# A change to a kernel

A Trainium2 kernel in raw Bass. Each change is traced through the code before it is run; then its result is given, and at the end why.

## The inputs

From the reference program:

~~~python
D_MODEL = 1024
BATCH = 1
SEQ = 512
DEPTH = 1
CHUNK = 64
HEAD_DIM = 64
ROPE_THETA = 10000.0
EPS = 1e-6
MAX_POS_OFFSET = 4096
SWA_Q_HEADS = 8
SWA_KV_HEADS = 2
SWA_WINDOW = 128
SWA_WINDOW_CHUNKS = SWA_WINDOW // CHUNK
SWA_Q_W = SWA_Q_HEADS * HEAD_DIM
SWA_KV_W = SWA_KV_HEADS * HEAD_DIM
SB_HEADS = 8
SB_W = SB_HEADS * HEAD_DIM
SB_QBLOCK = 128
IN_SPLITS = (SWA_Q_W, SWA_KV_W, SWA_KV_W, SB_W, SB_W, SB_W, D_MODEL, D_MODEL)
IN_W = sum(IN_SPLITS)
PEER_HEADS = 8
PEER_NKEYS = 128
PEER_EXPERTS = PEER_NKEYS * PEER_NKEYS
PEER_TOPK = 16
PEER_DKEY = 256
PEER_HALF = PEER_DKEY // 2
PEER_TOKEN_BLOCK = 128
N_MOD = 6
kernel_name = 'hybrid_swa_stickbreak_peer_block'
_drawn_inputs = setup_inputs
def setup_inputs(seed: int = 0) -> dict:
    key = jax.random.key(seed)
    ks = jax.random.split(key, 18)
    f32 = jnp.float32
    D = D_MODEL
    x = jax.random.normal(ks[0], (BATCH, SEQ, D), f32)
    c = jax.random.normal(ks[1], (BATCH, D), f32)
    offs = jax.random.randint(ks[2], (BATCH, 1), 0, MAX_POS_OFFSET, dtype=jnp.int32)
    positions = offs + jnp.arange(SEQ, dtype=jnp.int32)[None, :]
    norm1_g = 1.0 + 0.02 * jax.random.normal(ks[3], (DEPTH, D), f32)
    norm2_g = 1.0 + 0.02 * jax.random.normal(ks[4], (DEPTH, D), f32)
    final_g = 1.0 + 0.02 * jax.random.normal(ks[5], (D,), f32)
    w_ada = jax.random.normal(ks[6], (DEPTH, D, N_MOD * D), f32) * D ** -0.5
    b_ada = 0.02 * jax.random.normal(ks[7], (DEPTH, N_MOD * D), f32)
    w_in = jax.random.normal(ks[8], (DEPTH, D, IN_W), f32) * D ** -0.5
    sinks = 0.5 * jax.random.normal(ks[9], (DEPTH, SWA_Q_HEADS), f32)
    w_up_swa = jax.random.normal(ks[10], (DEPTH, SWA_Q_W, D), f32) * SWA_Q_W ** -0.5
    w_up_sb = jax.random.normal(ks[11], (DEPTH, SB_W, D), f32) * SB_W ** -0.5
    w_out = jax.random.normal(ks[12], (DEPTH, D, D), f32) * D ** -0.5
    w_query = jax.random.normal(ks[13], (DEPTH, D, PEER_HEADS * PEER_DKEY), f32) * D ** -0.5
    sub_keys = jax.random.normal(ks[14], (DEPTH, PEER_HEADS, 2, PEER_NKEYS, PEER_HALF), f32) * PEER_HALF ** -0.5
    expert_u = jax.random.normal(ks[15], (DEPTH, PEER_EXPERTS, D), f32) * D ** -0.5
    expert_v = 0.5 * jax.random.normal(ks[16], (DEPTH, PEER_EXPERTS, D), f32)
    return {'x': x, 'c': c, 'positions': positions, 'norm1_g': norm1_g, 'norm2_g': norm2_g,
            'final_g': final_g, 'w_ada': w_ada, 'b_ada': b_ada, 'w_in': w_in, 'sinks': sinks,
            'w_up_swa': w_up_swa, 'w_up_sb': w_up_sb, 'w_out': w_out, 'w_query': w_query,
            'sub_keys': sub_keys, 'expert_u': expert_u, 'expert_v': expert_v}
def setup_inputs(seed=0):
    import zlib
    import numpy as np
    out = dict(_drawn_inputs(seed))
    spreads = {}
    factors = {'norm1_g': 3.198, 'final_g': 2.694, 'sinks': 64.0, 'norm2_g': 4.296}
    for name, (base, spread) in spreads.items():
        noise = np.random.default_rng([zlib.crc32(name.encode()), seed]).standard_normal(out[name].shape)
        drawn = base * np.exp(spread * noise) if base else spread * noise
        out[name] = __import__('jax').numpy.asarray(drawn.astype(out[name].dtype))
    for name, factor in factors.items():
        out[name] = (out[name] * factor).astype(out[name].dtype)
    return out
~~~

## The kernel

This version passes the check below. Parts that the changes do not touch are left out, as marked.

~~~python
from contextlib import ExitStack
import numpy as np
import concourse.bass as bass
from concourse import mybir
P = 128
T = 512
D = 1024
TT = T // P
DC = D // P
NMOD = 6
HD = 64
PAIRS = 4
HEADS = 8
# ... lines 14 to 20 stand in the diff
EPS = 1e-6
BIG = -1e30
LOWEST = -3.0e38
MAGIC = 12582912.0
TWO_PI = 2 * np.pi
C1 = 6.28125
C2 = float(np.float32(1935.0 * 2.0 ** -20))
C3 = float(TWO_PI - C1 - C2)
ALU = mybir.AluOpType
ACT = mybir.ActivationFunctionType
F32 = mybir.dt.float32
F32R = mybir.dt.float32r
# ... lines 33 to 40 stand in the diff
        self.engine, self.sem, self.n, self.at = engine, sem, 0, 0
    def __call__(self, instruction, apart=False):
        instruction.then_inc(self.sem, 1)
        self.n += 1
        if apart:
            self.wait_apart(self.sem, self.at + self.n)
        else:
            self.engine.wait_ge(self.sem, self.at + self.n)
    def wait_apart(self, sem, value):
        self.engine.wait_ge(sem, value)
        self.engine.memset(self.pad, 0.0)
    def enter(self, i, per_turn):
        self.before, self.per = self.n, per_turn
        self.at, self.n = i * per_turn + self.before, 0
    def leave(self, turns):
        assert self.n == self.per, (self.n, self.per)
        self.at, self.n = 0, self.before + turns * self.per
def row(a, i):
    return a[bass.ds(i, 1), :, :].rearrange("a p n -> p (a n)")
def build(nc, xT, small, consts, pos, w_ada, w_kava, w_pair, w_gate, w_up, w_out, w_qry, skT, euT, ev, outT):
    with ExitStack() as ctx:
        def sb(name, shape, dt=F32):
            return ctx.enter_context(nc.sbuf_tensor(name, shape, dt))
        def sem(name):
            return ctx.enter_context(nc.semaphore(name))
        ps = [ctx.enter_context(nc.psum_tensor(f"bank{n}", [P, 512], F32)) for n in range(8)]
        gelu_dram = nc.dram_tensor("gelu_scratch", (NK, P, T), F32, kind="Internal").ap()
        gates_dram = nc.dram_tensor("gates_scratch", (NK, P, T), F32, kind="Internal").ap()
        cst = sb("cst", [P, K_END])
# ... lines 70 to 79 left out
        ident = cst[:, K_ID:K_ID + P]
# ... lines 81 to 83 left out
        ARENA = 164 * 256
        arena_at = -(-nc.sbuf_base // 64) * 64
        arena = nc.alloc_sbuf_tensor_at("arena", [P, ARENA], F32, offset=arena_at)
        top = [0]
        def carve(*shape, split=None):
            n = int(np.prod(shape))
            if split:
                a = nc.alloc_sbuf_tensor_at(split, [P, n], F32R, offset=arena_at + 4 * top[0])[:]
            else:
                a = arena[:, top[0]:top[0] + n]
            top[0] += n
            assert top[0] <= ARENA, top[0]
            if len(shape) == 2:
                a = a.rearrange("p (a b) -> p a b", a=shape[0])
            if len(shape) == 3:
                a = a.rearrange("p (a b c) -> p a b c", a=shape[0], b=shape[1])
            return a
        ring = carve(4, 4096)
        front = top[0]
# ... lines 103 to 115 left out
        prob = carve(TT, 256)
        probT = carve(TT, 256)
        spl = carve(4, T)
        atB = carve(4, T)
# ... lines 120 to 126 stand in the diff
        ma = carve(2, T)
        mb = carve(2, T)
        merged = carve(DC, T)
        yA = arena[:, ARENA - 2 * PAIRS * T:ARENA - PAIRS * T].rearrange("p (a b) -> p a b", a=PAIRS)
        yB = arena[:, ARENA - PAIRS * T:ARENA].rearrange("p (a b) -> p a b", a=PAIRS)
        assert max(top[0], att_end) <= ARENA - 2 * PAIRS * T, (top[0], att_end)
        squares2 = yB[:, 2:4, :]
        top[0] = 0
        stages = (carve(NK, 64), carve(NK, 64))
# ... lines 136 to 156 left out
        top[0] = 0
        ute = carve(2, DC * P)
        gele = carve(2, T)
        assert top[0] <= 2 * 4096
        top[0] = top_k_at
# ... lines 162 to 164 left out
        top[0] = max(top[0], top_k_end)
        hs = carve(2 * DC, T, split="h_split").rearrange("p (s k) n -> p s k n", s=2)
        top[0] = 0
# ... lines 168 to 175 left out
        smalls_in, x_in, kava_in, pair_in, sk_in = map(sem, ("smalls_in", "x_in", "kava_in", "pair_in", "sk_in"))
        ring_in = [sem(f"ring_in{s}") for s in range(4)]
        ring_free = [sem(f"ring_free{s}") for s in range(4)]
        ada_ready, ada_summed = sem("ada_ready"), sem("ada_summed")
        hi_ready, h_split, u_hi, u_split, v_hi, v_split, a_split = map(sem, (
            "hi_ready", "h_split", "u_hi", "u_split", "v_hi", "v_split", "a_split"))
        cact_ready, mod_ready = sem("cact_ready"), sem("mod_ready")
        sq_ready, sq_summed, var_ready, root_ready, norm_part, h_ready = map(sem, (
            "sq_ready", "sq_summed", "var_ready", "root_ready", "norm_part", "h_ready"))
        dve_steps, act_steps = sem("dve_steps"), sem("act_steps")
        angle_ready, trig_ready = sem("angle_ready"), sem("trig_ready")
# ... lines 187 to 192 stand in the diff
            "sb_scored", "abs_ready", "log_ready", "sp_ready", "sb_summed", "at_ready", "ob_done", "ob_out"))
        gate_done, sig_ready, up_done, merged_ready = map(sem, ("gate_done", "sig_ready", "up_done", "merged_ready"))
        out_done, x_ready = sem("out_done"), sem("x_ready")
        qry_done, qry_ready, score_done, score_ready, score_used = map(sem, (
            "qry_done", "qry_ready", "score_done", "score_ready", "score_used"))
        best_ready, best_exp, slots_ready, slotsT_done, slotsT_ready = map(sem, (
            "best_ready", "best_exp", "slots_ready", "slotsT_done", "slotsT_ready"))
        hot_ready = [sem("hot_ready0"), sem("hot_ready1")]
        hot_done = [sem("hot_done0"), sem("hot_done1")]
        staged = [sem("staged0"), sem("staged1")]
        g_out = [sem("g_out0"), sem("g_out1")]
        stage_free = [sem("stage_free0"), sem("stage_free1")]
        e_in = [sem(f"e_in{e}") for e in range(2)]
        u_in = [sem(f"u_in{e}") for e in range(RING)]
        v_in = [sem(f"v_in{e}") for e in range(RING)]
        g_in = [sem(f"g_in{e}") for e in range(RING)]
        e_out = [sem(f"e_out{e}") for e in range(2)]
        gelu_out = [sem(f"gelu_out{e}") for e in range(RING)]
        s_done, gelu_ready, w_ready, a_hi, v_done = map(sem, ("s_done", "gelu_ready", "w_ready", "a_hi", "v_done"))
        last_turn = (NK - EARLY) // RING - 1
        y_ready, y_out = sem("y_ready"), sem("y_out")
        def start(engine, *sems):
            for s in sems:
                engine.sem_inc(s, FREE)
        block = ctx.enter_context(nc.Block())
        @block.sync
        def _(sp):
            sp.dma_start(sml[:], small).then_inc(smalls_in, 16)
            sp.dma_start(cst[:], consts).then_inc(smalls_in, 16)
            sp.dma_start(ang.bitcast(I32), pos.to_broadcast([P, T])).then_inc(smalls_in, 16)
            sp.dma_start(x[:], xT).then_inc(x_in, 16)
# ... lines 224 to 241 stand in the diff
                             w_out[4 * s:4 * s + 4, :, :].rearrange("m p n -> p m n")).then_inc(ring_in[s], 16)
            sp.wait_ge(out_done, DC)
            sp.dma_start(skt, skT).then_inc(sk_in, 16)
            with sp.Fori(0, HEADS // 2) as r:
                sp.wait_ge(qry_done, r * 4 + FREE)
                sp.wait_ge(s_done, r * 2 + FREE)
# ... lines 248 to 253 stand in the diff
            with sp.Fori(1, (NK - EARLY) // RING) as r:
                for e in range(RING):
                    sp.wait_ge(u_split, r * RING + (e + 1 - RING))
                    sp.dma_start(ut[:, e, :], row(euT, r * RING + (EARLY + e))).then_inc(u_in[e], 16)
            for c in range(2):
                sp.wait_ge(g_out[c], 32 * (T // 128))
            def load_v(r, first):
                for e in range(RING):
                    n = r * RING + e
                    if not first:
                        sp.wait_ge(v_split, r * RING + (e + 1 - RING))
                    sp.dma_start(vt[:, e, :], row(ev, n)).then_inc(v_in[e], 16)
                    if not first:
                        sp.wait_ge(w_ready, r * RING + (e + 1 - RING))
                    sp.dma_start(gt[:, e, :], row(gates_dram, n)).then_inc(g_in[e], 16)
                    if first:
# ... lines 270 to 279 stand in the diff
            sp.wait_ge(y_out, 16)
        @block.gpsimd
        def _(pool):
            start(pool, *stage_free)
            pool.wait_ge(va_done, 1)
            with pool.Fori(0, PAIRS) as i:
                pool.wait_ge(proj_done, i * 4 + 1)
                pool.dma_start(pairw.rearrange("p k n -> p (k n)"), row(w_pair, i)).then_inc(pair_in, 16)
            with pool.Fori(0, T // 128) as q:
                for c in range(2):
                    for b in range(2):
                        pool.wait_ge(staged[b], q * 16 + (8 * c + 8) + FREE)
                    for i0 in range(0, NK, NK // 2):
                        pool.dma_start(gates_dram[i0:i0 + NK // 2, :, bass.ds(q * 128 + c * 64, 64)].rearrange("i j t -> j i t"),
                                       stages[c][:, i0:i0 + NK // 2, :]).then_inc(g_out[c], 16)
                    pool.wait_ge(g_out[c], q * 32 + 32)
# ... lines 296 to 302 stand in the diff
                    pe.matmul(ps[7][:], ones, squares[:, k % 2, :], start=(k == 0), stop=(k == DC - 1)).then_inc(sq_summed, 1)
            def ada_sum(n, b, bank, col):
                pe.wait_ge(ada_ready, n + 1)
                for m in range(4):
                    last = pe.matmul(bank[:, bass.ds(col + m, 1)], adap[:, b, m * P:(m + 1) * P], ones[:, 0:1], start=True, stop=True)
# ... lines 308 to 319 left out
                                     start=(k == 0), stop=(k == DC - 1))
            last.then_inc(va_done, 1)
            pe.wait_ge(q_raw_ready, 1)
# ... lines 323 to 332 stand in the diff
                    last.then_inc(proj_done, 1)
                for t in range(TT):
                    for k in range(DC):
# ... lines 336 to 342 left out
                pe.matmul(ps[4][:], cst[:, K_ROT:K_ROT + P], qraw, start=True, stop=True).then_inc(rot_done, 1)
                pe.wait_ge(evac_done, i * 3 + 3)
                pe.wait_ge(rope_ready, i + 2)
                for a in range(2):
# ... lines 347 to 354 stand in the diff
                            last = pe.matmul(at, qR[lo:hi, t * P:(t + 1) * P], kR[lo:hi, (t - 1) * P:(t + 1) * P],
                                             start=False, stop=True)
                    last.then_inc(swa_scored, 1)
                    pe.wait_ge(at_ready, i * 8 + a * 4 + FREE)
# ... lines 359 to 368 stand in the diff
                    for b in range(4):
                        pe.matmul(ps[4 + b][:, b * P:T], cst[:, K_NTRI:K_NTRI + P], spl[:, b, b * P:T], start=False, stop=False,
                                  skip_group_check=True)
# ... lines 372 to 378 stand in the diff
                        for c in ((1,) if t == 0 else (0, 1)):
                            last = pe.matmul(ps[0][lo:hi, t * P:(t + 1) * P], vA[:, t - 1 + c, lo:hi],
                                             probT[:, t, c * P:(c + 1) * P], start=(c == 0 or t == 0), stop=(c == 1))
                    last.then_inc(oa_done, 1)
                    for b in range(4):
                        pe.wait_ge(at_ready, i * 8 + (a * 4 + b + 1) + FREE)
                        last = pe.matmul(ps[1][lo:hi, b * P:T], vB[:, b, lo:hi], atB[:, b, b * P:T], start=(b == 0), stop=(b == 3),
                                         skip_group_check=True)
                    last.then_inc(ob_done, 1)
                    if a == 0:
                        pe.wait_ge(oa_out, i * 2 + 1 + FREE)
                        pe.wait_ge(ob_out, i * 2 + 1 + FREE)
# ... lines 391 to 415 stand in the diff
                for k in range(DC):
                    last = pe.matmul(ps[m % 2][:], w[:, k, :], merged[:, k, :], start=(k == 0), stop=(k == DC - 1))
                last.then_inc(out_done, 1)
            rms_sum(DC, squares2)
            pe.wait_ge(h_ready, 2 * DC)
# ... lines 421 to 427 stand in the diff
                        for k in range(DC):
                            last = pe.matmul(ps[c][:], w[:, k, c * P:(c + 1) * P], h[:, k, :], start=(k == 0), stop=(k == DC - 1))
                        last.then_inc(qry_done, 1)
                    pe.wait_ge(qry_ready, r * 4 + (s * 2 + 2) + FREE)
                    pe.wait_ge(score_ready, r * 4 + s * 2 + FREE)
                    for c in range(2):
                        for t in range(TT):
                            last = pe.matmul(ps[2 + c][:, t * P:(t + 1) * P], qv[:, c, t * P:(t + 1) * P],
                                             skt[:, bass.ds(r * 4 + (s * 2 + c), 1), :].rearrange("p a n -> p (a n)"), start=True, stop=True)
                        last.then_inc(score_done, 1)
                    pe.wait_ge(e_in[s], r * 16 + 16)
                    pe.wait_ge(gelu_ready, r * 2 + FREE)
# ... lines 440 to 445 stand in the diff
                for t in range(TT):
                    last = pe.transpose(ps[f][:, t * P:(t + 1) * P], slots[:, f, t, :], ident)
                last.then_inc(slotsT_done, 1)
            pe.wait_ge(slotsT_ready, 3)
            PASSES = ((0, 0), (1, 0), (0, 1))
            def scores(r, e):
                pe.wait_ge(u_split, r * RING + (e + 1))
                pe.wait_ge(gelu_ready, r * RING + (EARLY + e - 1) + FREE)
                for k in range(DC):
                    for q, (wp, xp) in enumerate(PASSES):
                        last = pe.matmul(ps[e % 2][:], us[:, e % 2, wp, k * P:(k + 1) * P], hs[:, xp, k, :],
                                         start=(k == 0 and q == 0), stop=(k == DC - 1 and q == 2))
                last.then_inc(s_done, 1)
# ... lines 459 to 487 left out
        def _(sa):
            start(sa, at_ready, qry_ready, score_ready, gelu_ready, *staged, *e_out, *gelu_out)
            act_ = nc.scalar.activation
# ... lines 491 to 517 left out
            with sa.Fori(0, PAIRS) as i:
                sa.wait_ge(proj_done, i * 4 + 2)
                act_(qraw, ps[0][:], ACT.Copy, scale=HD ** -0.5).then_inc(q_raw_ready, 1)
                for c, dst in ((1, qB), (2, kB), (3, vB.rearrange("p a b -> p (a b)"))):
                    sa.wait_ge(proj_done, i * 4 + (2 + c))
                    act_(dst, ps[c][:], ACT.Copy, scale=HD ** -0.5 if c == 1 else 1.0).then_inc(evac_done, 1)
                for a in range(2):
                    for b in range(4):
                        sa.wait_ge(sb_scored, i * 8 + (a * 4 + b + 1))
                        act_(spl[:, b, b * P:T], ps[4 + b][:, b * P:T], ACT.Abs).then_inc(abs_ready, 1)
                    for b in range(4):
                        sa.wait_ge(abs_ready, i * 8 + (a * 4 + b + 1))
                        act_(spl[:, b, b * P:T], spl[:, b, b * P:T], ACT.Exp, scale=-1.0).then_inc(act_steps, 1)
                    sa.wait_ge(max_ready, i * 2 + (a + 1))
                    for t in range(TT):
                        act_(prob[:, t, :], ps[t // 2][:, (t % 2) * 256:(t % 2) * 256 + 256], ACT.Exp,
                             bias=mx[:, 4 + t:5 + t], accum_out=sk4[:, t:t + 1]).then_inc(swa_exp, 1)
                    act_(sk4[:, 4:8], mx[:, 4:8], ACT.Exp, bias=sml[:, bass.ds(i * 2 + (S_SINK + a), 1)]).then_inc(swa_exp, 1)
                    for b in range(4):
                        sa.wait_ge(act_steps, i * 8 + (a * 4 + b + 1))
# ... lines 538 to 554 stand in the diff
            sa.wait_ge(mod_ready, 2)
            modulate(1, mul2, 3)
            for k in range(DC):
                sa.wait_ge(h_ready, DC + k + 1)
                act_(hs[:, 0, k, :], h[:, k, :], ACT.Copy).then_inc(hi_ready, 1)
            with sa.Fori(0, HEADS // 2) as r:
                for s in range(2):
                    sa.wait_ge(score_done, r * 4 + 2 * s + FREE)
                    for c in range(2):
                        sa.wait_ge(qry_done, r * 4 + (2 * s + c + 1) + FREE)
                        act_(qv[:, c, :], ps[c][:], ACT.Copy).then_inc(qry_ready, 1)
                    sa.wait_ge(score_used, r * 2 + s + FREE)
                    for c in range(2):
                        sa.wait_ge(score_done, r * 4 + (2 * s + c + 1) + FREE)
                        act_(sc[:, c, :, :].rearrange("p a b -> p (a b)"), ps[2 + c][:], ACT.Copy).then_inc(score_ready, 1)
                    sa.wait_ge(s_done, r * 2 + (s + 1) + FREE)
                    sa.wait_ge(e_out[s], r * 16 + FREE)
                    act_(gele[:, s, :], ps[4 + s][:], ACT.Gelu).then_inc(gelu_ready, 1)
                    sa.wait_ge(gelu_ready, r * 2 + (s + 1) + FREE)
# ... lines 574 to 579 stand in the diff
            def u_high(r, e):
                sa.wait_ge(u_in[e], r * 16 + 16)
                act_(us[:, e % 2, 0, :], ut[:, e, :], ACT.Copy).then_inc(u_hi, 1)
            def gelus(r, e, ahead=True):
                sa.wait_ge(s_done, r * RING + (EARLY + e + 1) + FREE)
                sa.wait_ge(gelu_out[e], r * 16 + FREE)
                act_(gel[:, e, :], ps[e % 2][:], ACT.Gelu).then_inc(gelu_ready, 1)
                if ahead:
                    u_high(r + (e + 2) // RING, (e + 2) % RING)
                sa.wait_ge(gelu_ready, r * RING + (EARLY + e + 1) + FREE)
                sa.dma_start(row(gelu_dram, r * RING + (EARLY + e)), gel[:, e, :]).then_inc(gelu_out[e], 16)
            for c in range(2):
                sa.wait_ge(e_out[c], 16 * EARLY // 2 + FREE)
            u_high(0, 0)
            u_high(0, 1)
            with sa.Fori(0, T // 128) as q:
                for c in range(2):
                    sa.wait_ge(stage_free[c], q + FREE)
                    with sa.Fori(0, 2) as r:
                        for e in range(RING):
                            gelus(q * 4 + r + 2 * c, e)
                            for b in range(2):
                                sa.wait_ge(hot_done[b], q * 16 + r * 4 + (8 * c + e + 1) + FREE)
                                act_(stages[c][:, :, bass.ds(r * 32 + (e * 8 + b * 4), 4)],
                                     ps[2 + b][:].rearrange("p (t i) -> p i t", t=4), ACT.Copy).then_inc(staged[b], 1)
# ... lines 605 to 609 left out
            def v_high(r, e):
                sa.wait_ge(v_in[e], r * 16 + 16)
                if not isinstance(r, int) or e >= 2:
                    sa.wait_ge(v_done, r * RING + (e - 1) + FREE)
                act_(vs[:, e % 2, 0, :], vt[:, e, :], ACT.Copy).then_inc(v_hi, 1)
            for e in range(RING):
                v_high(0, e)
            with sa.Fori(1, NK // RING) as r:
                for e in range(RING):
                    v_high(r, e)
            sa.wait_ge(x_ready, 2 * DC)
            squares(2 * DC, squares3)
# ... lines 622 to 628 stand in the diff
            def inv_rms(n):
                ve.wait_ge(sq_summed, n * DC)
                nv.tensor_scalar(var[:], ps[7][:], 1.0 / D, EPS, ALU.mult, ALU.add).then_inc(var_ready, 1)
                ve.wait_ge(root_ready, n)
                step(nv.reciprocal(rstd[:], rstd[:]))
            def ada_product(n, slot, b, loads):
                ve.wait_ge(ring_in[slot], loads * 16)
                if not isinstance(n, int) or n >= 2:
                    ve.wait_ge(ada_summed, n - 1)
                w = ring[:, slot, :].rearrange("p (k n) -> p k n", k=DC)
                step(nv.tensor_scalar(adap[:, b, :], w[:, 0, :], cact[:, 0:1], None, ALU.mult))
                for k in range(1, DC):
                    ins = nv.scalar_tensor_tensor(adap[:, b, :], w[:, k, :], cact[:, k:k + 1], adap[:, b, :], ALU.mult, ALU.add)
                    if k < DC - 1:
                        step(ins)
                ins.then_inc(ada_ready, 1)
                ve.wait_ge(ada_ready, n + 1)
                ve.sem_inc(ring_free[slot], 1)
            ve.wait_ge(smalls_in, 48)
            step(nv.tensor_copy(turn, ang.bitcast(I32)))
            step(nv.tensor_scalar(ang, turn, cst[:, K_INV:K_INV + 1], None, ALU.mult))
            for dst, quarter in ((sinT, 0.0), (cosT, 0.25)):
                step(nv.tensor_scalar(turn, ang, 1 / TWO_PI, quarter, ALU.mult, ALU.add))
                step(nv.tensor_scalar(turn, turn, MAGIC, None, ALU.add))
                step(nv.tensor_scalar(turn, turn, -MAGIC, None, ALU.add))
                step(nv.scalar_tensor_tensor(dst, turn, -C1, ang, ALU.mult, ALU.add))
                step(nv.scalar_tensor_tensor(dst, turn, -C2, dst, ALU.mult, ALU.add))
# ... lines 656 to 668 stand in the diff
            def rope(n, dst):
                ve.wait_ge(q_raw_ready, n)
                step(nv.tensor_tensor(dst, qraw, cosT, ALU.mult))
                ve.wait_ge(rot_done, n)
                step(nv.tensor_tensor(ang, ps[4][:], sinT, ALU.mult))
                nv.tensor_tensor(dst, dst, ang, ALU.add).then_inc(rope_ready, 1)
            ve.wait_ge(trig_ready, 2)
            rope(1, kR)
            with ve.Fori(0, PAIRS) as i:
                step.enter(i, 24)
# ... lines 679 to 681 left out
                for a in range(2):
                    lo, hi = a * HD, (a + 1) * HD
                    ve.wait_ge(swa_scored, i * 2 + (a + 1))
                    for c in range(2):
                        ins = nv.tensor_reduce(mx[:, 2 * c:2 * c + 2], ps[c][:].rearrange("p (a b) -> p a b", a=2), AX.X, ALU.max)
                    step(ins)
                    nv.tensor_scalar(mx[:, 4:8], mx[:, 0:4], sml[:, bass.ds(i * 2 + (S_SINK + a), 1)], -1.0,
                                     ALU.max, ALU.mult).then_inc(max_ready, 1)
                    ve.wait_ge(swa_exp, i * 10 + (a * 5 + 5))
                    step(nv.tensor_tensor(sk4[:, 8:12], sk4[:, 0:4], sk4[:, 4:8], ALU.add))
                    step(nv.reciprocal(sk4[:, 12:16], sk4[:, 8:12]))
                    for t in range(TT):
                        ins = nv.tensor_scalar(prob[:, t, :], prob[:, t, :], sk4[:, 12 + t:13 + t], None, ALU.mult)
                    ins.then_inc(prob_ready, 1)
                    for b in range(4):
                        ve.wait_ge(log_ready, i * 8 + (a * 4 + b + 1))
                        ins = nv.scalar_tensor_tensor(spl[:, b, b * P:T], ps[4 + b][:, b * P:T], 0.0, spl[:, b, b * P:T],
                                                      ALU.max, ALU.add)
                    step(ins)
# ... lines 701 to 706 stand in the diff
                    nv.tensor_copy(yB[lo:hi, bass.ds(i, 1), :].rearrange("p a n -> p (a n)"), ps[1][lo:hi, :]).then_inc(ob_out, 1)
                step.leave(PAIRS)
# ... lines 709 to 724 stand in the diff
            inv_rms(2)
            for k in range(DC):
                nv.tensor_tensor(h[:, k, :], x[:, k, :], rstd[:], ALU.mult).then_inc(norm_part, 1)
# ... lines 728 to 730 left out
            with ve.Fori(0, HEADS) as i:
                step.enter(i, 13)
                step.wait_apart(score_ready, i * 2 + 2 + FREE)
                every = [(c, t) for c in range(2) for t in range(TT)]
                for c, t in every:
                    ins = nv.max(tv[:, c, t, 0:8], sc[:, c, t, :])
                step(ins, apart=True)
                for c, t in every:
                    nv.max_index(ti[:, c, t, 0:8], tv[:, c, t, 0:8], sc[:, c, t, :])
                    ins = nv.match_replace(sc2[:, c, t, :], tv[:, c, t, 0:8], sc[:, c, t, :], LOWEST)
                ins.then_inc(score_used, 1)
                step.wait_apart(score_used, i + 1 + FREE)
                for c, t in every:
                    ins = nv.max(tv[:, c, t, 8:16], sc2[:, c, t, :])
# ... lines 745 to 747 left out
                for t in range(TT):
                    ins = nv.tensor_tensor(cand[:, t, :].rearrange("p (a b) -> p a b", a=TOPK),
# ... lines 750 to 752 left out
                for t in range(TT):
                    ins = nv.max(bv[:, t, 0:8], cand[:, t, :])
                step(ins, apart=True)
                for t in range(TT):
                    nv.max_index(bi[:, t, 0:8], bv[:, t, 0:8], cand[:, t, :])
                    ins = nv.match_replace(cand2[:, t, :], bv[:, t, 0:8], cand[:, t, :], LOWEST)
                step(ins, apart=True)
                for t in range(TT):
                    ins = nv.max(bv[:, t, 8:16], cand2[:, t, :])
                step(ins, apart=True)
                for t in range(TT):
                    ins = nv.max_index(bi[:, t, 8:16], bv[:, t, 8:16], cand2[:, t, :])
# ... lines 765 to 771 left out
                for c in range(2):
                    ins = nv.tensor_tensor(pick[:, c, :, :], bijf[:, c, :].unsqueeze(2).to_broadcast([P, TT * TOPK, TOPK]),
                                           cst[:, K_IOTA:K_IOTA + TOPK].unsqueeze(1).to_broadcast([P, TT * TOPK, TOPK]), ALU.is_equal)
                step(ins)
                for c in range(2):
                    p4 = pick[:, c, :, :].rearrange("p (t s) k -> p t s k", t=TT)
                    ins = nv.tensor_tensor(p4, p4, tif[:, c, :, :].unsqueeze(2).to_broadcast([P, TT, TOPK, TOPK]), ALU.mult)
# ... lines 779 to 794 left out
            with ve.Fori(0, WITH_G // RING) as r:
                for e in range(RING):
                    for b in range(2):
                        ve.wait_ge(hot_done[b], r * 4 + e + FREE)
                        for q in range(4):
                            def col(f):
# ... lines 801 to 830 left out
            for k in range(DC):
                nv.scalar_tensor_tensor(h[:, k, :], x[:, k, :], sml[:, S_GF + k:S_GF + k + 1], rstd[:], ALU.mult, ALU.mult).then_inc(y_ready, 1)
def constants():
# ... lines 834 to 839 left out
    k[:, K_SBM:K_SBM + P] = np.where(p >= f, BIG, 0.0)
    k[:, K_CAUS:K_CAUS + P] = p < f
    half = HD // 2
    for m in range(P):
        if m % HD < half:
            k[m + half, K_ROT + m] = -1.0
        else:
            k[m - half, K_ROT + m] = 1.0
    k[:, K_IOTA:K_IOTA + P] = f
# ... lines 849 to 855 stand in the diff
           w_up_swa, w_up_sb, w_out, w_query, sub_keys, expert_u, expert_v):
    import concourse.bacc as bacc
    from concourse.bass_utils import run_bass_kernel_spmd
    def columns(v):
        return np.asarray(v).reshape(-1, P).T
    def tiles(w):
        w = np.asarray(w)
        return w.reshape(w.shape[0] // P, P, w.shape[1]).transpose(1, 0, 2)
    order = np.array([h * HD + d for i in range(PAIRS) for h in (i, i + PAIRS) for d in range(HD)])
# ... lines 865 to 872 left out
    gate = np.stack([tiles(np.concatenate([g[:, m * P:(m + 1) * P], g[:, D + m * P:D + (m + 1) * P]], 1)).reshape(P, -1)
# ... lines 874 to 896 left out
~~~

## The check

Each version is built for the chip and then run in the instruction-level simulator with its race detector on. The run must end, and the outputs must be finite and agree with the reference within bounds. A version can fail by a data race, a semaphore race, a deadlock, NaN or inf, wrong values, a read of memory that it has not written, or a refusal by the build. The simulator fills memory that was never written with NaN and refuses most reads of bytes that still belong to an earlier tile.

## Change 1, to the kernel above

~~~diff
--- before.py
+++ after.py
@@ -14,7 +14,7 @@
 TOPK = 16
 NK = 128
 RING = 4
-EARLY = 8
+EARLY = 12
 WITH_G = T // 8
 ADA = (5, 5, 1, 1)
 FREE = 1
@@ -33,8 +33,8 @@
 U32 = mybir.dt.uint32
 I32 = mybir.dt.int32
 AX = mybir.AxisListType
-(K_ID, K_ONE, K_NTRI, K_NONE, K_SBM, K_CAUS, K_ROT, K_IOTA, K_SWA0, K_SWA, K_INV, K_END) = (
-    0, 128, 256, 384, 512, 640, 768, 896, 1024, 1280, 1536, 1537)
+(K_ID, K_ONE, K_NTRI, K_NONE, K_SBM, K_CAUS, K_ROT, K_IOTA, K_NEVER, K_SWA, K_INV, K_END) = (
+    0, 128, 256, 384, 512, 640, 768, 896, 1024, 1152, 1408, 1409)
 S_C, S_G1, S_G2, S_GF, S_B, S_SINK, S_END = 0, 8, 16, 24, 32, 80, 88
 class Steps:
     def __init__(self, engine, sem):
@@ -120,7 +120,14 @@
         adap = carve(2, T)
         mx = carve(8)
         sk4 = carve(16)
+        early_gates = carve(DC, T)
         att_end = top[0]
+        top[0] = front - 1024
+        ident_r = carve(P, split="ident_r")
+        window_r = carve(256, split="window_r")
+        never_r = carve(P, split="never_r")
+        after_r = carve(P, split="after_r")
+        assert top[0] <= front
         top[0] = front
         siga = carve(2, T)
         sigb = carve(2, T)
@@ -187,6 +194,7 @@
         proj_done, q_raw_ready, rot_done, rope_ready, evac_done = map(sem, (
             "proj_done", "q_raw_ready", "rot_done", "rope_ready", "evac_done"))
         va_done, va_ready = sem("va_done"), sem("va_ready")
+        masks_ready, early_in, early_ready = sem("masks_ready"), sem("early_in"), sem("early_ready")
         swa_scored, max_ready, swa_exp, prob_ready, probT_done, probT_ready, oa_done, oa_out = map(sem, (
             "swa_scored", "max_ready", "swa_exp", "prob_ready", "probT_done", "probT_ready", "oa_done", "oa_out"))
         sb_scored, abs_ready, log_ready, sp_ready, sb_summed, at_ready, ob_done, ob_out = map(sem, (
@@ -224,18 +232,22 @@
             for n in range(4):
                 sp.dma_start(ring[:, n, :], w_ada[n]).then_inc(ring_in[n], 16)
             sp.dma_start(kavaw, w_kava).then_inc(kava_in, 16)
+            sp.wait_ge(ring_free[2], 1 + FREE)
             with sp.Fori(0, PAIRS) as i:
                 for a in range(2):
                     sp.wait_ge(ring_free[a], i + 1 + FREE)
                     sp.dma_start(ring[:, a, :], row(w_ada, i * 2 + (4 + a))).then_inc(ring_in[a], 16)
-            for m in range(DC):
-                s = m % 4
-                if m < 4:
-                    sp.wait_ge(ring_free[s], ADA[s] + FREE)
-                else:
-                    sp.wait_ge(up_done, s + 1)
-                sp.dma_start(ring[:, s, 0:2048], w_gate[m]).then_inc(ring_in[s], 16)
-                sp.dma_start(ring[:, s, 2048:3072], w_up[m]).then_inc(ring_in[s], 16)
+                sp.wait_ge(gate_done, i * 2 + FREE)
+                sp.dma_start(ring[:, 2, 0:2048], row(w_gate, i)).then_inc(early_in, 16)
+            for s in (0, 1, 3, 2):
+                sp.wait_ge(ring_free[s], ADA[s] + FREE)
+                sp.dma_start(ring[:, s, 2048:3072], w_up[s]).then_inc(ring_in[s], 16)
+                if s == 2:
+                    sp.wait_ge(gate_done, 2 * PAIRS + FREE)
+                sp.dma_start(ring[:, s, 0:2048], w_gate[4 + s]).then_inc(ring_in[s], 16)
+            for s in range(4):
+                sp.wait_ge(up_done, s + 1)
+                sp.dma_start(ring[:, s, 2048:3072], w_up[4 + s]).then_inc(ring_in[s], 16)
             for s in range(2):
                 sp.wait_ge(up_done, 4 + s + 1)
                 sp.dma_start(ring[:, s, :].rearrange("p (m n) -> p m n", m=4),
@@ -248,6 +260,9 @@
                 for s in range(2):
                     sp.dma_start(ring[:, 2 + s, 0:2048], row(w_qry, r * 2 + s)).then_inc(ring_in[2 + s], 16)
                     sp.dma_start(ute[:, s, :], row(euT, r * 2 + s)).then_inc(e_in[s], 16)
+            for n in range(HEADS, EARLY):
+                sp.wait_ge(s_done, n - 1 + FREE)
+                sp.dma_start(ute[:, n % 2, :], euT[n]).then_inc(e_in[n % 2], 16)
             sp.wait_ge(slotsT_ready, 3)
             for e in range(RING):
                 sp.dma_start(ut[:, e, :], euT[EARLY + e]).then_inc(u_in[e], 16)
@@ -270,10 +285,11 @@
                         sp.wait_ge(e_out[e % 2], 16 * EARLY // 2 + FREE)
                     sp.dma_start(gl[:, e, :], row(gelu_dram, n)).then_inc(g_in[e], 16)
             load_v(0, True)
-            load_v(1, False)
-            with sp.Fori(2, NK // RING) as r:
-                for e in range(RING):
-                    sp.wait_ge(gelu_out[e], (r - 1) * 16 + FREE)
+            for r in range(1, EARLY // RING):
+                load_v(r, False)
+            with sp.Fori(EARLY // RING, NK // RING) as r:
+                for e in range(RING):
+                    sp.wait_ge(gelu_out[e], (r - (EARLY // RING - 1)) * 16 + FREE)
                 load_v(r, False)
             sp.wait_ge(y_ready, DC)
             sp.dma_start(outT, h[:]).then_inc(y_out, 16)
@@ -296,7 +312,7 @@
                     pool.sem_inc(stage_free[c], 1)
         @block.tensor
         def _(pe):
-            start(pe, *hot_done, qry_done, score_done, s_done, v_done)
+            start(pe, gate_done, *hot_done, qry_done, score_done, s_done, v_done)
             def rms_sum(first, squares):
                 for k in range(DC):
                     pe.wait_ge(sq_ready, first + k + 1)
@@ -323,10 +339,12 @@
             pe.matmul(ps[4][:], cst[:, K_ROT:K_ROT + P], qraw, start=True, stop=True).then_inc(rot_done, 1)
             pe.wait_ge(va_ready, 1)
             pe.wait_ge(rope_ready, 1)
+            pe.wait_ge(masks_ready, 1)
             with pe.Fori(0, PAIRS) as i:
                 pe.wait_ge(pair_in, i * 16 + 16)
                 pe.wait_ge(oa_out, i * 2 + FREE)
                 pe.wait_ge(ob_out, i * 2 + FREE)
+                pe.wait_ge(early_ready, i * 2 + FREE)
                 for c in range(3):
                     for k in range(DC):
                         last = pe.matmul(ps[c][:], pairw[:, k, c * P:(c + 1) * P], h[:, k, :], start=(k == 0), stop=(k == DC - 1))
@@ -347,8 +365,11 @@
                     lo, hi = a * HD, (a + 1) * HD
                     for t in range(TT):
                         at = ps[t // 2][:, (t % 2) * 256:(t % 2) * 256 + 256]
-                        mask = cst[:, K_SWA0:K_SWA0 + 256] if t == 0 else cst[:, K_SWA:K_SWA + 256]
-                        pe.matmul(at, ident, mask, start=True, stop=False)
+                        if t == 0:
+                            pe.matmul(at[:, 0:P], ident_r, never_r, start=True, stop=True)
+                            pe.matmul(at[:, P:2 * P], ident_r, window_r[:, P:2 * P], start=True, stop=False)
+                        else:
+                            pe.matmul(at, ident_r, window_r, start=True, stop=False)
                         if t == 0:
                             last = pe.matmul(at[:, P:2 * P], qR[lo:hi, 0:P], kR[lo:hi, 0:P], start=False, stop=True)
                         else:
@@ -359,10 +380,16 @@
                     for b in range(4):
                         pe.matmul(ps[4 + b][:, b * P:T], kB[lo:hi, b * P:(b + 1) * P], qB[lo:hi, b * P:T],
                                   start=True, stop=True).then_inc(sb_scored, 1)
+                    pe.wait_ge(early_in, i * 16 + 16)
+                    pe.wait_ge(early_ready, i * 2 + a + FREE)
+                    for k in range(DC):
+                        last = pe.matmul(ps[2][:], ring[:, 2, k * 256 + a * P:k * 256 + (a + 1) * P], h[:, k, :],
+                                         start=(k == 0), stop=(k == DC - 1))
+                    last.then_inc(gate_done, 1)
                     pe.wait_ge(prob_ready, i * 2 + (a + 1))
                     for t in range(TT):
                         for c in range(2):
-                            last = pe.transpose(ps[2 + t // 2][:, (t % 2) * 256 + c * P:(t % 2) * 256 + (c + 1) * P],
+                            last = pe.transpose(ps[1 + t // 2 * 2][:, (t % 2) * 256 + c * P:(t % 2) * 256 + (c + 1) * P],
                                                 prob[:, t, c * P:(c + 1) * P], ident)
                     last.then_inc(probT_done, 1)
                     pe.wait_ge(sp_ready, i * 8 + (a * 4 + 4))
@@ -372,7 +399,7 @@
                         for c in range(b + 1, 4):
                             pe.matmul(ps[4 + b][:, c * P:T], cst[:, K_NONE:K_NONE + P], spl[:, c, c * P:T], start=False, stop=False,
                                       skip_group_check=True)
-                        pe.matmul(ps[4 + b][:, b * P:(b + 1) * P], ident, cst[:, K_SBM:K_SBM + P], start=False, stop=True,
+                        pe.matmul(ps[4 + b][:, b * P:(b + 1) * P], ident_r, after_r, start=False, stop=True,
                                   skip_group_check=True).then_inc(sb_summed, 1)
                     pe.wait_ge(probT_ready, i * 2 + (a + 1))
                     for t in range(TT):
@@ -391,25 +418,27 @@
             pe.wait_ge(oa_out, 2 * PAIRS + FREE)
             pe.wait_ge(ob_out, 2 * PAIRS + FREE)
             pe.wait_ge(mod_ready, 2)
-            with pe.Fori(0, 2) as r:
-                for s in range(4):
-                    b = 4 * (s % 2)
-                    pe.wait_ge(ring_in[s], r * 32 + (16 * ADA[s] + 32))
-                    pe.wait_ge(merged_ready, r * 4 + max(s - 1, 0) + FREE)
-                    wg = ring[:, s, 0:2048].rearrange("p (k n) -> p k n", k=DC)
-                    wu = ring[:, s, 2048:3072].rearrange("p (k n) -> p k n", k=2 * PAIRS)
+            pe.wait_ge(early_ready, 2 * PAIRS + FREE)
+            for m in range(DC):
+                s, b = m % 4, 4 * (m % 2)
+                pe.wait_ge(ring_in[s], 16 * ADA[s] + (32 if m < 4 else 48))
+                if m >= 2:
+                    pe.wait_ge(merged_ready, m - 1 + FREE)
+                wg = ring[:, s, 0:2048].rearrange("p (k n) -> p k n", k=DC)
+                wu = ring[:, s, 2048:3072].rearrange("p (k n) -> p k n", k=2 * PAIRS)
+                if m >= 4:
                     for c in range(2):
                         for k in range(DC):
                             last = pe.matmul(ps[b + c][:], wg[:, k, c * P:(c + 1) * P], h[:, k, :], start=(k == 0), stop=(k == DC - 1))
                         last.then_inc(gate_done, 1)
-                    for c, y in enumerate((yA, yB)):
-                        for k in range(PAIRS):
-                            last = pe.matmul(ps[b + 2 + c][:], wu[:, c * PAIRS + k, :], y[:, k, :], start=(k == 0), stop=(k == PAIRS - 1))
-                    last.then_inc(up_done, 1)
+                for c, y in enumerate((yA, yB)):
+                    for k in range(PAIRS):
+                        last = pe.matmul(ps[b + 2 + c][:], wu[:, c * PAIRS + k, :], y[:, k, :], start=(k == 0), stop=(k == PAIRS - 1))
+                last.then_inc(up_done, 1)
             pe.wait_ge(merged_ready, DC + FREE)
             for m in range(DC):
                 if m % 4 == 0:
-                    pe.wait_ge(ring_in[m // 4], 16 * ADA[m // 4] + 32 * 2 + 16)
+                    pe.wait_ge(ring_in[m // 4], 16 * ADA[m // 4] + 48 + 16)
                 if m >= 2:
                     pe.wait_ge(x_ready, m - 1)
                 w = ring[:, m // 4, (m % 4) * 1024:(m % 4 + 1) * 1024].rearrange("p (k n) -> p k n", k=DC)
@@ -421,7 +450,7 @@
             pe.wait_ge(sk_in, 16)
             with pe.Fori(0, HEADS // 2) as r:
                 for s in range(2):
-                    pe.wait_ge(ring_in[2 + s], r * 16 + (16 * ADA[2 + s] + 32 * 2 + 16))
+                    pe.wait_ge(ring_in[2 + s], r * 16 + (16 * ADA[2 + s] + 48 + 16))
                     pe.wait_ge(qry_ready, r * 4 + s * 2 + FREE)
                     w = ring[:, 2 + s, 0:2048].rearrange("p (k n) -> p k n", k=DC)
                     for c in range(2):
@@ -440,6 +469,12 @@
                     for k in range(DC):
                         last = pe.matmul(ps[4 + s][:], ute[:, s, k * P:(k + 1) * P], h[:, k, :], start=(k == 0), stop=(k == DC - 1))
                     last.then_inc(s_done, 1)
+            for n in range(HEADS, EARLY):
+                pe.wait_ge(e_in[n % 2], n // 2 * 16 + 16)
+                pe.wait_ge(gelu_ready, min(n - 1, HEADS) + FREE)
+                for k in range(DC):
+                    last = pe.matmul(ps[4 + n % 4][:], ute[:, n % 2, k * P:(k + 1) * P], h[:, k, :], start=(k == 0), stop=(k == DC - 1))
+                last.then_inc(s_done, 1)
             pe.wait_ge(slots_ready, 3 * HEADS)
             pe.wait_ge(score_ready, 2 * HEADS + FREE)
             for f in range(3):
@@ -538,17 +573,22 @@
                         act_(spl[:, b, b * P:T], spl[:, b, b * P:T], ACT.Ln, bias=1.0).then_inc(log_ready, 1)
                     sa.wait_ge(probT_done, i * 2 + (a + 1))
                     for c in range(2):
-                        last = act_(probT[:, 2 * c:2 * c + 2, :].rearrange("p a b -> p (a b)"), ps[2 + c][:], ACT.Copy)
+                        last = act_(probT[:, 2 * c:2 * c + 2, :].rearrange("p a b -> p (a b)"), ps[1 + 2 * c][:], ACT.Copy)
                     last.then_inc(probT_ready, 1)
                     for b in range(4):
                         sa.wait_ge(sb_summed, i * 8 + (a * 4 + b + 1))
                         act_(atB[:, b, b * P:T], ps[4 + b][:, b * P:T], ACT.Exp).then_inc(at_ready, 1)
-            with sa.Fori(0, DC // 2) as r:
-                for s in range(2):
-                    sa.wait_ge(merged_ready, r * 2 + FREE)
-                    for c, dst in enumerate((siga, sigb)):
-                        sa.wait_ge(gate_done, r * 4 + (s * 2 + c + 1))
-                        act_(dst[:, s, :], ps[4 * s + c][:], ACT.Sigmoid).then_inc(sig_ready, 1)
+            for m in range(DC):
+                if m >= 2:
+                    sa.wait_ge(merged_ready, m - 1 + FREE)
+                for c, dst in enumerate((siga, sigb)):
+                    if m < 4:
+                        sa.wait_ge(early_ready, 2 * m + c + 1 + FREE)
+                        gate = early_gates[:, 2 * m + c, :]
+                    else:
+                        sa.wait_ge(gate_done, 2 * m + c + 1 + FREE)
+                        gate = ps[4 * (m % 2) + c][:]
+                    act_(dst[:, m % 2, :], gate, ACT.Sigmoid).then_inc(sig_ready, 1)
             sa.wait_ge(x_ready, DC)
             squares(DC, squares2)
             root(2)
@@ -574,6 +614,12 @@
                     sa.dma_start(row(gelu_dram, r * 2 + s), gele[:, s, :]).then_inc(e_out[s], 16)
                     sa.wait_ge(best_ready, r * 2 + (s + 1))
                     act_(bv.rearrange("p a b -> p (a b)"), bv.rearrange("p a b -> p (a b)"), ACT.Exp).then_inc(best_exp, 1)
+            for n in range(HEADS, EARLY):
+                sa.wait_ge(s_done, n + 1 + FREE)
+                sa.wait_ge(e_out[n % 2], n // 2 * 16 + FREE)
+                act_(gele[:, n % 2, :], ps[4 + n % 4][:], ACT.Gelu).then_inc(gelu_ready, 1)
+                sa.wait_ge(gelu_ready, n + 1 + FREE)
+                sa.dma_start(gelu_dram[n], gele[:, n % 2, :]).then_inc(e_out[n % 2], 16)
             for f in range(3):
                 sa.wait_ge(slotsT_done, f + 1)
                 act_(slotsT[:, f, :], ps[f][:], ACT.Copy).then_inc(slotsT_ready, 1)
@@ -622,7 +668,7 @@
             root(3)
         @block.vector
         def _(ve):
-            start(ve, *ring_free, oa_out, ob_out, merged_ready, score_used)
+            start(ve, early_ready, *ring_free, oa_out, ob_out, merged_ready, score_used)
             nv = nc.vector
             step = Steps(ve, dve_steps)
             step.pad = pad[:]
@@ -656,13 +702,18 @@
                 step(nv.scalar_tensor_tensor(dst, turn, -C3, dst, ALU.mult, ALU.add))
                 step(nv.tensor_scalar(dst, dst, quarter * TWO_PI, None, ALU.add))
                 nv.tensor_scalar(dst, dst, -3.1415925, 3.1415925, ALU.max, ALU.min).then_inc(angle_ready, 1)
+            ve.wait_ge(cact_ready, 1)
+            for n in range(2):
+                ada_product(n, n, n % 2, 1)
             inv_rms(1)
             for k in range(DC):
                 ve.wait_ge(x_in, 16)
                 nv.tensor_tensor(h[:, k, :], x[:, k, :], rstd[:], ALU.mult).then_inc(norm_part, 1)
-            ve.wait_ge(cact_ready, 1)
-            for n in range(4):
+            for n in range(2, 4):
                 ada_product(n, n, n % 2, 1)
+            for dst, col in ((ident_r, K_ID), (window_r, K_SWA), (never_r, K_NEVER), (after_r, K_SBM)):
+                ins = nv.tensor_copy(dst, cst[:, col:col + dst.shape[-1]])
+            ins.then_inc(masks_ready, 1)
             ve.wait_ge(ada_summed, 4)
             step(nv.tensor_tensor(mod[:, 0:16], ps[6][:, 0:16], sml[:, S_B:S_B + 16], ALU.add))
             nv.scalar_tensor_tensor(mul1[:], part(1), 1.0, sml[:, S_G1:S_G1 + DC], ALU.add, ALU.mult).then_inc(mod_ready, 1)
@@ -701,6 +752,8 @@
                     for b in range(4):
                         nv.tensor_tensor(spl[:, b, b * P:(b + 1) * P], spl[:, b, b * P:(b + 1) * P], cst[:, K_CAUS:K_CAUS + P],
                                          ALU.mult).then_inc(sp_ready, 1)
+                    ve.wait_ge(gate_done, i * 2 + (a + 1) + FREE)
+                    nv.tensor_copy(early_gates[:, bass.ds(i * 2 + a, 1), :].rearrange("p a n -> p (a n)"), ps[2][:]).then_inc(early_ready, 1)
                     ve.wait_ge(oa_done, i * 2 + (a + 1))
                     nv.tensor_copy(yA[lo:hi, bass.ds(i, 1), :].rearrange("p a n -> p (a n)"), ps[0][lo:hi, :]).then_inc(oa_out, 1)
                     ve.wait_ge(ob_done, i * 2 + (a + 1))
@@ -709,16 +762,13 @@
             ve.wait_ge(ada_summed, 12)
             step(nv.tensor_tensor(mod[:, 16:48], ps[7][:, 0:32], sml[:, S_B + 16:S_B + 48], ALU.add))
             nv.scalar_tensor_tensor(mul2[:], part(4), 1.0, sml[:, S_G2:S_G2 + DC], ALU.add, ALU.mult).then_inc(mod_ready, 1)
-            with ve.Fori(0, DC // 2) as r:
-                step.enter(r, 2)
-                for s in range(2):
-                    ve.wait_ge(sig_ready, r * 4 + (s * 2 + 2))
-                    ve.wait_ge(up_done, r * 2 + (s + 1))
-                    nv.tensor_tensor(ma[:, s, :], siga[:, s, :], ps[4 * s + 2][:], ALU.mult)
-                    step(nv.tensor_tensor(mb[:, s, :], sigb[:, s, :], ps[4 * s + 3][:], ALU.mult))
-                    nv.tensor_tensor(merged[:, bass.ds(r * 2 + s, 1), :].rearrange("p a n -> p (a n)"),
-                                     ma[:, s, :], mb[:, s, :], ALU.add).then_inc(merged_ready, 1)
-                step.leave(DC // 2)
+            for m in range(DC):
+                b = m % 2
+                ve.wait_ge(sig_ready, 2 * m + 2)
+                ve.wait_ge(up_done, m + 1)
+                nv.tensor_tensor(ma[:, b, :], siga[:, b, :], ps[4 * b + 2][:], ALU.mult)
+                step(nv.tensor_tensor(mb[:, b, :], sigb[:, b, :], ps[4 * b + 3][:], ALU.mult))
+                nv.tensor_tensor(merged[:, m, :], ma[:, b, :], mb[:, b, :], ALU.add).then_inc(merged_ready, 1)
             for m in range(DC):
                 ve.wait_ge(out_done, m + 1)
                 nv.scalar_tensor_tensor(x[:, m, :], ps[m % 2][:], part(2, m), x[:, m, :], ALU.mult, ALU.add).then_inc(x_ready, 1)
@@ -849,7 +899,7 @@
     q, c = np.arange(P)[:, None] // HD, np.arange(2 * P)[None, :] // HD - 2
     ok = (c == q) | (c == q - 1)
     k[:, K_SWA:K_SWA + 256] = np.where(ok, 0.0, BIG)
-    k[:, K_SWA0:K_SWA0 + 256] = np.where(ok & (c >= 0), 0.0, BIG)
+    k[:, K_NEVER:K_NEVER + P] = BIG
     k[:, K_INV] = np.float32(10000.0) ** (-(np.arange(P) % half).astype(np.float32) / np.float32(half))
     return k
 def kernel(x, c, positions, norm1_g, norm2_g, final_g, w_ada, b_ada, w_in, sinks,
~~~

### Trace

1. Hunks in order.
- `EARLY` goes 8 → 12.
- The constants drop K_SWA0, add K_NEVER at 1024..1152, and move K_SWA to 1152, K_INV to 1408 and K_END to 1409.
- `early_gates` (4096 words) joins the attention carve. Four F32R masks go at `front - 1024`.
- New semaphores are masks_ready, early_in and early_ready.
- SP: gates 0..3 go through ring slot 2 during attention. The later gate/up loads are reordered. Early expert loads 8..11 are added, and the `load_v` split is changed.
- PE: `gate_done` starts at FREE. Masks are F32R, a gate matmul goes to bank 2, probT moves to banks 1 and 3, the merge loop is unrolled, waits become 48, and early experts use banks 4..7.
- ACT: probT banks, sigmoid sources and early gelus change.
- DVE: ada products 0,1 move ahead of `inv_rms(1)`. Mask copies, early gate copies and an unrolled merge are added.
- `constants()` fills K_NEVER.

2. Mask placement. `ring = carve(4, 4096)` makes front 16384, so the masks occupy 15360..16000, which is slot 3 columns 3072..3712. Do they collide with ring traffic? Slot 3 first holds all 4096 columns of `w_ada[3]`. `ada_product(3)` ends with `ve.wait_ge(ada_ready, n + 1)`, and the copies follow it. Later slot 3 loads cover 0:2048 and 2048:3072, and w_qry uses 0:2048. Full-width w_out goes only to slots 0 and 1. Total 128+256+128+128 = 640 words, under 1024. No collision.

3. Who writes the masks before the first read? The DVE copies from cst after `smalls_in` 48, and the last copy increments masks_ready. PE waits for 1 before the loop. Both operands of each mask matmul are F32R, and the output is fp32 PSUM. Old K_SWA0 columns 0..127 had c < 0, hence all BIG, and columns 128..255 equal K_SWA's. So never_r plus `window_r[:, P:2 * P]` gives the same mask. Rounding -1e30 still leaves exp at 0, and identity times 0 is 0.

4. The t == 0 groups in bank 0. The first has start and stop on columns 0..127. The second, on 128..255, clears the bank's bits but not its data. The qR/kR matmul then accumulates on 128..255, whose bits were just set. t = 1 starts only after that sum is finished. The Trainium skill's PSUM page says `first_mm` clears bits, not data, so the never block survives.

5. Bank 1 now takes transposes for t = 0,1 and bank 3 for t = 2,3: `1 + t // 2 * 2` gives 1, 3. ACT reads `ps[1 + 2 * c]`, also 1, 3. Is bank 1 still holding scores? prob_ready comes after DVE's wait on `swa_exp` i*10+a*5+5, so all exp reads are over. The ob matmul into bank 1 comes after probT_ready. At a = 1 the a = 0 output was drained by the `ob_out` wait. Ordered both ways.

6. Bank 2 gate. Trip 0, a = 0: PE waits early_in 16 and early_ready 1 (FREE), and gate_done becomes 2. DVE waits 0+1+1 = 2, copies, and early_ready becomes 2. a = 1 waits 2, and gate_done is 3. SP trip 1 waits gate_done 3 before reloading slot 2. Trip 3, a = 1: early_ready 8, gate_done 9, DVE waits 9. The next projection writes bank 2 after `early_ready, i * 2 + FREE`. Within a trip, evac_done i*3+3 has released the kB projection. Weight columns `k * 256 + a * P` match the later layout's c.

7. Can SP, PE and DVE lock? SP trip i loads ada slots 0,1 after ring_free i+2, then waits only for gates of trip i-1, then loads the gate. PE asks for early_in before prob_ready, and DVE's work before that point does not need this gate. The prewait `ring_free[2]` 2 needs product 2, whose load is unconditional. No cycle.

8. Semaphore totals after attention. Slot 0: 80 + 32 = 112, and PE m = 0 waits 112. Slot 2: 16 + 32 = 48, m = 2 waits 48. Slot 2's gate load waits gate_done 9, its last early reader. `w_up[4+s]` waits up_done s+1, and m ≥ 4 waits 16*ADA+48. w_out reaches 16*ADA+64, and w_qry starts at 80 on slot 2 = 16+48+16. m = 4, c = 0 raises gate_done to 10, and ACT waits 2*4+0+1+1 = 10. m = 7, c = 1: 17 on both sides. Counts agree.

9. Merge reuse. m = 2 waits merged_ready 2, so m = 0 was merged. siga/sigb have the same distance. m = 1 writes banks 6,7 after mod_ready 2, which covers DVE's read of bank 7. The unrolled loop takes 8 plain steps; the counter moves by 8, as the old `leave` did.

10. Does ACT's first sigmoid come too soon? It waits only early_ready 2, long met, so siga/sigb (front..front+2048) may be written while PE still reads vA, probT, vB and atB for the last head. prob, probT, spl and atB are carved after the left-out lines. What lies in the first 2048 words is in lines 103 to 115, unseen. A leading pairw (4096 words) would be dead by then, since PE matmuls complete in order and ACT's last `sb_summed` follows the projections. A vB there would race. The printed code does not decide.

11. Does early_gates overlap siga..merged, which ends at front+8192? Before early_gates come 1024+1024+2048+2048+1024+24 = 7192 printed words plus the left-out carves. pairw alone (`pairw[:, k, c * P...]`, 8 by 512) plausibly adds 4096 and clears it. The total against ARENA - 4096 cannot be formed.

12. Ada products 0,1 now wait cact_ready before inv_rms(1). If ACT made cact after root(1), this would hang. If `squares` aliased adap, it would race. Both sit in left-out lines, and nothing printed shows either. Neither product waits ada_summed (n < 2), and PE's sums do not hold back the RMS path.

13. Early experts. n = 8: SP waits s_done 8, so block 6 has left ute[0]. PE waits e_in[0] 80 = 5 loads. gelu_ready 8 frees bank 4 of block 6. n = 9: gelu_ready 9 frees bank 5. n = 10, 11 take banks 6, 7, last read by earlier phases. ACT waits s_done n+2 and e_out n//2*16+1. At the end each slot has 6 outs, 97 = `16 * EARLY // 2 + FREE`. `slotsT` comes afterwards, and its wait covers PE's next use of banks 0..2.

14. Main expert loop. scores(0,0) waits gelu_ready 12, i.e. 11 finished, all slotsT reads done too. load_v(1), load_v(2) read rows 4..11, all early and complete by the e_out waits. Trip r = 3 reads row 12, needing one gelu_out: (3-2)*16+1 = 17. Trip 31 needs 29 outs, and (128-12)/4 = 29 trips provide them. Rows match.

15. Weighing. Every printed count, bank hand-over and buffer reuse closes. The riskiest new access is the gate matmul and copy in bank 2, closed by `pe.wait_ge(early_ready, i * 2 + a + FREE)` and its projection twin. The residual risks are ACT's early siga write, the moved ada products and the arena sum, all over unseen lines. The forecast is a pass.

Verdict before the run: it passes the check (chance of passing: 77 in 100).

### Result

The version passed the check.

## Why change 1 passed

A near version failed with a data race:

~~~text
PsumBankConflict: PSUM bank conflict (core 0): Activation READ(bank6) and the earlier PE WRITE(bank6) both use PSUM bank 6, partitions 0-31, and nothing orders them: the earlier instruction is PE instruction #150 and engine Activation is only synchronized with PE instructions through #142.
Prior Instruction I-700 :  PE Matmult out=[dt.float32@bank6_set:[[512, 128], [1, 256]]] in=[dt.float32@h_set+1536:[[4096, 128], [1, 256]], dt.float32@arena_49_set+8960:[[41984, 128], [1, 128]]] start_tensor_calc=False stop_tensor_calc=False tile_size=(128, 128) tile_position=(0, 0) 
[cut]
~~~

From that version to this one:

~~~diff
--- before.py
+++ after.py
@@ -345,4 +345,5 @@
                 pe.wait_ge(oa_out, i * 2 + FREE)
                 pe.wait_ge(ob_out, i * 2 + FREE)
+                pe.wait_ge(early_ready, i * 2 + FREE)
                 for c in range(3):
                     for k in range(DC):
@@ -383,12 +384,11 @@
                     pe.wait_ge(early_ready, i * 2 + a + FREE)
                     for k in range(DC):
-                        w = ring[:, 2, k * 256 + a * P:k * 256 + (a + 1) * P]
-                        pe.matmul(ps[6][:, 0:256], w, h[:, k, 0:256], start=False, stop=(k == DC - 1), skip_group_check=True)
-                        last = pe.matmul(ps[7][:, P:P + 256], w, h[:, k, 256:512], start=False, stop=(k == DC - 1), skip_group_check=True)
+                        last = pe.matmul(ps[2][:], ring[:, 2, k * 256 + a * P:k * 256 + (a + 1) * P], h[:, k, :],
+                                         start=(k == 0), stop=(k == DC - 1))
                     last.then_inc(gate_done, 1)
                     pe.wait_ge(prob_ready, i * 2 + (a + 1))
                     for t in range(TT):
                         for c in range(2):
-                            last = pe.transpose(ps[2 + t // 2][:, (t % 2) * 256 + c * P:(t % 2) * 256 + (c + 1) * P],
+                            last = pe.transpose(ps[1 + t // 2 * 2][:, (t % 2) * 256 + c * P:(t % 2) * 256 + (c + 1) * P],
                                                 prob[:, t, c * P:(c + 1) * P], ident)
                     last.then_inc(probT_done, 1)
@@ -574,5 +574,5 @@
                     sa.wait_ge(probT_done, i * 2 + (a + 1))
                     for c in range(2):
-                        last = act_(probT[:, 2 * c:2 * c + 2, :].rearrange("p a b -> p (a b)"), ps[2 + c][:], ACT.Copy)
+                        last = act_(probT[:, 2 * c:2 * c + 2, :].rearrange("p a b -> p (a b)"), ps[1 + 2 * c][:], ACT.Copy)
                     last.then_inc(probT_ready, 1)
                     for b in range(4):
@@ -754,8 +754,5 @@
                                          ALU.mult).then_inc(sp_ready, 1)
                     ve.wait_ge(gate_done, i * 2 + (a + 1) + FREE)
-                    for half, free in enumerate((ps[6][:, 0:256], ps[7][:, P:P + 256])):
-                        ins = nv.tensor_copy(early_gates[:, bass.ds(i * 2 + a, 1), half * 256:(half + 1) * 256].rearrange("p a n -> p (a n)"),
-                                             free)
-                    ins.then_inc(early_ready, 1)
+                    nv.tensor_copy(early_gates[:, bass.ds(i * 2 + a, 1), :].rearrange("p a n -> p (a n)"), ps[2][:]).then_inc(early_ready, 1)
                     ve.wait_ge(oa_done, i * 2 + (a + 1))
                     nv.tensor_copy(yA[lo:hi, bass.ds(i, 1), :].rearrange("p a n -> p (a n)"), ps[0][lo:hi, :]).then_inc(oa_out, 1)
~~~

The most fragile place is where the eight gate matmuls put their sum while ScalarE and VectorE still read the stick-breaking scores in banks 4 to 7. The near version used the unused columns of banks 6 and 7: `ps[6][:, 0:256]` beside scores at 256:512. The message names a PE write of 256 columns to bank 6 (#150, h offset 1536, so k = 3) and an Activation read of bank 6, synchronized with PE only through #142. That read is likely the `ACT.Abs` pass, released by `sb_scored` alone.

Disjoint columns do not help: the Trainium skill's PSUM page puts the collision at bank × quadrant, and the message says the same for partitions 0-31.

This version accumulates in `ps[2]`. ScalarE's read of the kB projection there ends before `evac_done, i * 3 + 3`. DVE's copy waits `gate_done`, and the next writer waits `early_ready, i * 2 + a + FREE`. The next trip's projection waits the added `early_ready, i * 2 + FREE`. The transposes leave bank 2 for bank 1, whose score reads `prob_ready` closes. ACT's copy follows, and `probT_ready` precedes the PV matmul into bank 1.

The trace in hindsight. The forecast was right. Step 6 decided it, with step 5 closing the move to bank 1: early_ready 1, 2 and 8, and gate_done 2, 3 and 9, recount correctly. Steps 10, 11 and 12 rest on left-out lines; step 11 also assumes 4096 words for `pairw`. The simulator pass settles, for the check, that the early `siga` write, the arena placement and the moved ada products cause no reported race, hang or refusal. None of this was run on a chip. Step 6 covers bank 2 but does not discuss why banks 4 to 7 would have been unsafe.

To carry over. When a new matmul is slipped between existing phases, list every other engine still reading or writing its PSUM bank, unused columns included, and find the semaphore that orders each against it.
